# Transformer block: gated delta and differential attention heads, then squared-ReLU MLP

A Trainium2 kernel in Tile, and a series of changes to it. Each change is traced through the code, then its result is given.

The kernel projects 512 tokens by `w_in`, runs eight gated-delta heads in pairs (`delta_proj`, `delta_tail`, `delta_scan`) and four differential-attention heads, and applies `w_o`, an MLP of 8192 hidden features and a final norm. Matrix operands of the projections and the MLP are split into a `hi` and a `lo` part and multiplied by three matmuls; most blocks of the MLP use seven-product block multiplication, with factors stored in `fscr` and read back by `recall`. Generators are advanced in turn by `weave`, `staggered` and `next`, so the order of the code interleaves several phases. Tiles share a fixed number of slots per tag in `bp` and PSUM banks under "acc" and "s". Tracked reads and writes of tiles order the engines and the DMAs.

## The inputs

The reference program's inputs, by name, type and shape:

~~~text
x: float32 [1, 512, 2048]
attn_norm: float32 [1, 2048]
w_in: float32 [1, 2048, 7184]
conv_w: float32 [1, 4, 3072]
a_log: float32 [1, 8]
dt_bias: float32 [1, 8]
dn_norm: float32 [1, 128]
lambda_q1: float32 [1, 128]
lambda_k1: float32 [1, 128]
lambda_q2: float32 [1, 128]
lambda_k2: float32 [1, 128]
df_norm: float32 [1, 256]
rel_bias: float32 [32, 4]
w_o: float32 [1, 2048, 2048]
mlp_norm: float32 [1, 2048]
w_up: float32 [1, 2048, 8192]
w_down: float32 [1, 8192, 2048]
final_norm: float32 [2048]
~~~

## The kernel

This version passes the check below. Parts that the changes do not touch are left out, as marked.

~~~python
import math
from contextlib import ExitStack, nullcontext
from itertools import chain
import numpy as np
import concourse.bass as bass
import concourse.tile as tile
from concourse import mybir
from concourse._compat import with_exitstack
from concourse.masks import make_identity
F32 = mybir.dt.float32
F32R = mybir.dt.float32r
AF = mybir.ActivationFunctionType
ALU = mybir.AluOpType
AX = mybir.AxisListType.X
P = 128
S = 512
NT = S // P
D = 2048
KD = D // P
NH = 8
NF = 4
DFF = 8192
NB = 32
NEG = -1.0e30
@with_exitstack
def hybrid_block(ctx: ExitStack, tc: tile.TileContext, x, attn_norm, w_in, conv_w, a_log, dt_bias,
# ... lines 27 to 29 left out
    V, A, G, T = nc.vector, nc.scalar, nc.gpsimd, nc.tensor
    cp = ctx.enter_context(tc.tile_pool(name="cp", bufs=1))
    mp = ctx.enter_context(tc.tile_pool(name="mp", bufs=1))
    bp = ctx.enter_context(tc.tile_pool(name="bp", bufs=1))
    dp = ctx.enter_context(tc.tile_pool(name="dp", bufs=1, space=bass.MemoryType.DRAM))
    ps = ctx.enter_context(tc.tile_pool(name="ps", bufs=1, space=bass.MemoryType.PSUM))
    BUFS = {"p": 10, "x": 2, "w": 8, "m": 2, "u": 16, "raw": 9, "hi": 3, "lo": 3}
    uid = [0]
    def big(tag, shape, dt=F32, nm=None):
        uid[0] += 1
        return bp.tile(shape, dt, tag=tag, bufs=BUFS[tag], name=f"{nm or tag}_{uid[0]}")
    def small(n, nm="sm", dt=F32):
        uid[0] += 1
        return mp.tile([P, n], dt, tag=f"small{n}", bufs=8, name=f"{nm}_{uid[0]}")
    def acc():
        uid[0] += 1
        return ps.tile([P, 512], F32, tag="acc", bufs=4, name=f"acc_{uid[0]}")
    def bank():
        uid[0] += 1
        return ps.tile([P, 512], F32, tag="s", bufs=4, name=f"s_{uid[0]}")
    sps = bank
    def flat(t):
        return t.rearrange("p c s -> p (c s)")
    def quad(t):
        return t.rearrange("p (c s) -> p c s", c=NT)
    def sumsq(src, col, on_act):
        junk = big("m", [P, 512], nm="junk")
        if on_act:
            return A.activation(junk, src, AF.Square, accum_out=col)
        else:
            return V.scalar_tensor_tensor(junk, src, 1.0, src, op0=ALU.mult, op1=ALU.mult, accum_out=col)
    floor = {}
    ident = cp.tile([P, P], F32, name="ident")
    make_identity(nc, ident)
    ones = cp.tile([P, P], F32, name="ones")
    G.memset(ones, 1.0)
    upper = cp.tile([P, P], F32, name="upper")
    G.affine_select(upper, ones, [[1, P]], ALU.is_ge, 0.0, base=0, channel_multiplier=-1)
    slow = cp.tile([P, P], F32, name="slow")
    G.affine_select(slow, ones, [[-1, P]], ALU.is_gt, 0.0, base=0, channel_multiplier=1)
    flip = cp.tile([P, P], F32, name="flip")
    G.affine_select(flip, ones, [[1, P]], ALU.is_equal, 0.0, base=-(P - 1), channel_multiplier=1)
    mhalf = cp.tile([P, 16], F32, name="mhalf")
    G.memset(mhalf, -0.5)
    vec = cp.tile([P, 135], F32, name="vec")
    nc.sync.dma_start(out=vec, in_=cols)
    cw = cp.tile([P, 96], F32, name="cw")
    V.tensor_scalar(cw, vec[:, 39:135], 0.5, None, op0=ALU.mult)
    g_attn, g_mlp, g_dn = vec[:, 0:16], vec[:, 16:32], vec[:, 32:33]
    g_df = cp.tile([P, 2], F32, name="g_df")
    lam_init = 0.8 - 0.6 * math.exp(-0.3 * 0)
    V.tensor_scalar(g_df, vec[:, 33:35], 1.0 - lam_init, None, op0=ALU.mult)
    alb = cp.tile([P, 16], F32, name="alb")
    A.dma_start(out=alb[:, 0:8], in_=bass.AP(a_log.tensor, a_log.offset, [[0, P], [1, 8]]))
    A.dma_start(out=alb[:, 8:16], in_=bass.AP(dt_bias.tensor, dt_bias.offset, [[0, P], [1, 8]]))
    ea = cp.tile([P, 8], F32, name="ea")
    A.activation(ea, alb[:, 0:8], AF.Exp)
    lp = cp.tile([P, 2], F32, name="lp")
# ... lines 88 to 91 left out
    le = cp.tile([P, 2], F32, name="le")
    A.activation(le, plam[:, 0:2], AF.Exp)
    lam = cp.tile([P, 1], F32, name="lam")
    V.scalar_tensor_tensor(lam, le[:, 0:1], lam_init, le[:, 1:2], op0=ALU.add, op1=ALU.subtract)
    def behind(name):
        return tc.issue_after(floor[name].ins) if name in floor else nullcontext()
    def rsqrt(dst, src, n, scale, eps):
        t = small(n, "rs")
        r = V.tensor_scalar(t, src, scale, eps, op0=ALU.mult, op1=ALU.add)
        G.tensor_tensor(dst, t, mhalf[:, 0:n], op=ALU.pow)
        return r
    def load_w(src, shape, chain=True, tag="raw"):
        raw = big(tag, [P, int(np.prod(shape[1:]))])
        with tc.issue_after(last_load[0].ins) if last_load[0] else nullcontext():
            d = nc.sync.dma_start(out=raw.rearrange("p (k n) -> p k n", k=shape[1]), in_=src)
        if chain:
            last_load[0] = d
        return raw
    last_load = [None]
    def parts(raw, k, tags=("hi", "lo")):
        n = raw.shape[1]
        hi, lo = (big(t, [P, n], F32R) for t in tags)
        with behind("square"):
            A.activation(hi, raw, AF.Copy)
        with behind("mean"):
            floor["lo"] = V.tensor_sub(lo, raw, hi.bitcast(F32))
        return tuple(z.rearrange("p (k n) -> p k n", k=k) for z in (hi, lo))
    def split(src, shape, tags=("hi", "lo"), tag="raw"):
        return parts(load_w(src, shape, tag=tag), shape[1], tags)
    def split_rows(psrc, scale):
        u = big("u", [P, 2, 512], F32R)
        hi, lo = u[:, 0, :], u[:, 1, :]
        if scale is None:
            A.activation(hi, psrc, AF.Copy)
            V.tensor_sub(lo, psrc, hi.bitcast(F32))
        else:
            A.activation(hi, psrc, AF.Identity, scale=scale)
            V.scalar_tensor_tensor(lo, psrc, scale, hi.bitcast(F32), op0=ALU.mult, op1=ALU.subtract)
        return hi, lo
# ... lines 131 to 150 left out
    def rms_cols(ss, n, eps):
        tot = small(n, "tot")
        V.tensor_reduce(tot, ss.rearrange("p (n q) -> p n q", n=n), axis=AX, op=ALU.add)
        rs = small(n, "rstd")
        floor["last mean"] = rsqrt(rs, tot, n, 1.0 / D, eps)
        return rs
    def cols_steps(po, w, col, act, parts_=1, tag="raw"):
        for u in range(2):
            hi, lo = split(w[u * 1024:(u + 1) * 1024, col:col + P].rearrange("(k p) n -> p k n", p=P), [P, 8, P], tag=tag)
            for j in range(8):
                k = u * 8 + j
                ah, al = act[k]
                T.matmul(po, lhsT=hi[:, j, :], rhs=ah, start=k == 0, stop=False)
                T.matmul(po, lhsT=hi[:, j, :], rhs=al, start=False, stop=False)
                T.matmul(po, lhsT=lo[:, j, :], rhs=ah, start=False, stop=k == KD - 1)
                if (j + 1) % (8 // parts_) == 0:
                    yield
    def rows_steps(po, w, col, n, act, ks=range(KD), by_token=0, done=None, ready=()):
        per = max(j for j in range(1, 1024 // n + 1) if len(ks) % j == 0)
        held = []
        def three(t, k, bh, bl):
            ah, al = act(k) if callable(act) else act[k]
            o = po[t][:, 0:n]
            st = slice(t * P, (t + 1) * P)
            T.matmul(o, lhsT=ah[:, st], rhs=bh, start=k == 0, stop=False)
            T.matmul(o, lhsT=ah[:, st], rhs=bl, start=False, stop=False)
            T.matmul(o, lhsT=al[:, st], rhs=bh, start=False, stop=k == KD - 1)
# ... lines 178 to 193 left out
        if held:
            for t in range(NT):
# ... lines 196 to 198 left out
                yield
    def run(g, n=None):
        for i, _ in enumerate(g):
            if n is not None and i + 1 >= n:
                return
    def weave(steps, *streams):
        for _ in steps:
            for g in streams:
                next(g, None)
    def staggered(*streams):
        live, step = list(streams), 0
        while live:
            for e in list(live):
                if step >= e[0] and next(e[1], live) is live:
                    live.remove(e)
            step += 1
            yield
    W = w_in[0]
    C_Z, C_DQ, C_DK, C_DV = 3072, 4112, 5136, 6160
    xraw, uT, first_z = [], [], []
    for u in range(KD // 2):
        xraw.append(load_w(xt[u * 256:(u + 1) * 256, :].rearrange("(k p) n -> p k n", p=P), [P, 2, 512], tag="w"))
        if u < 2:
            first_z.append(load_w(W[u * 256:(u + 1) * 256, C_Z:C_Z + 384].rearrange("(k p) n -> p k n", p=P), [P, 2, 384]))
    def scaled_rows(src, scale):
        u = big("u", [P, 2, 512], F32R)
        hi, lo = u[:, 0, :], u[:, 1, :]
        A.activation(hi, src, AF.Identity, scale=scale)
        V.scalar_tensor_tensor(lo, src, scale, hi.bitcast(F32), op0=ALU.mult, op1=ALU.subtract)
        return hi, lo
    def u_of(k):
        if k not in u_made:
            k0 = k - k % 2
            for i in range(2):
                u_made[k0 + i] = scaled_rows(xraw[k0 // 2][:, i * 512:(i + 1) * 512], g_attn[:, k0 + i:k0 + i + 1])
            if k0 == 0:
                first_z[:] = [parts(z, 2) for z in first_z]
        return u_made[k]
    u_made = {}
    rsx = cp.tile([P, 2, NT], F32, name="rsx")
    rsh = cp.tile([P, NT], F32, name="rsh")
    rrow = cp.tile([P, 512], F32, name="rrow")
# ... lines 241 to 259 left out
    szscr = [dp.tile([P, 1024], F32, name=f"szscr_{i}") for i in range(NH // 2)]
    yscr = [dp.tile([P, 1024], F32, name=f"yscr_{i}") for i in range(KD // 2)]
    sz = [big("w", [P, 2, NT, P], nm="sz") for _ in range(4)]
    ab = cp.tile([P, NT, 16], F32, name="ab")
# ... lines 264 to 281 left out
    NS = NH * NT
    beta = cp.tile([P, NH, NT], F32, name="beta")
    gg = cp.tile([P, NH, NT], F32, name="gg")
    bv = ab[:, :, 0:8].rearrange("p t h -> p h t")
    av = ab[:, :, 8:16].rearrange("p t h -> p h t")
    def s32(nm):
        uid[0] += 1
        return mp.tile([P, NH, NT], F32, tag="s32", bufs=6, name=f"{nm}_{uid[0]}")
# ... lines 290 to 313 left out
    dec = cp.tile([P, 3, NH, NT], F32, name="dec")
    gc = cp.tile([P, NS], F32, name="gc")
    gcscr = dp.tile([NS, P], F32, name="gcscr")
# ... lines 317 to 324 left out
    gcT = cp.tile([NS, P], F32, name="gcT")
    V.tensor_copy(gcT, pg[0:NS, 0:P])
    nc.sync.dma_start(out=gcscr, in_=gcT)
    rb = cp.tile([P, NF], F32, name="rb")
# ... lines 329 to 337 left out
    rscr = dp.tile([NF, 383], F32, name="rscr")
    A.dma_start(out=rscr, in_=brow)
    def conv_silu(po, tile_i, dst):
        z = big("x", [P, 2, 512], nm="cv")
        c, th = z[:, 0, :], z[:, 1, :]
        V.tensor_mul(th, po, rrow)
        A.activation(c, th, AF.Identity, scale=cw[:, 72 + tile_i:73 + tile_i])
        for sft in (1, 2, 3):
            j = 3 - sft
            V.scalar_tensor_tensor(c[:, sft:], th[:, 0:512 - sft], cw[:, 24 * j + tile_i:24 * j + tile_i + 1],
                                   c[:, sft:], op0=ALU.mult, op1=ALU.add)
        A.activation(th, c, AF.Tanh)
        V.scalar_tensor_tensor(dst, quad(th), 1.0, quad(c), op0=ALU.add, op1=ALU.mult)
    def bc(col, n=P):
        return col.unsqueeze(2).to_broadcast([P, NT, n])
    def b4(nm, tag="w"):
        return big(tag, [P, 8, P], nm=nm)
    def half(i):
        return slice(4 * i, 4 * i + 4)
    def delta_proj(b, st):
        st.update(b=b, heads=(2 * b, 2 * b + 1), kq=[])
        for i, hd in enumerate(st["heads"]):
            for a, off in ((0, 1024), (1, 0), (2, 2048)):
                po = acc()
                yield from cols_steps(po, W, off + hd * P, uT, 2)
                if a == 0:
                    st["kq"].append(b4("kq", "p").rearrange("p (c a) s -> p c a s", a=2))
                if a == 2 and i == 0:
                    st["vT"] = b4("vT", "p")
                dst = st["vT"][:, half(i), :] if a == 2 else st["kq"][i][:, :, a, :]
                conv_silu(po, (8, 0, 16)[a] + hd, dst)
    def delta_tail(st):
        h0, kq, vT = st["heads"][0], st["kq"], st["vT"]
        hs = slice(h0, h0 + 2)
        dm, pT = b4("dm", "p"), b4("pT", "p")
        kdec = b4("kdec")
        nrm = small(16, "nrm")
        for i, z, op in ((0, dm, ALU.max), (1, pT, ALU.min)):
            nc.sync.dma_start(out=flat(z), in_=bass.AP(gcscr.tensor, gcscr.offset + 4 * h0 * P, [[0, P], [1, 8 * P]]))
            for n in range(8):
                V.tensor_scalar(z[:, n, :], z[:, n, :], gc[:, 4 * h0 + n:4 * h0 + n + 1], 0.0, op0=ALU.subtract, op1=op)
            A.activation(flat(z), flat(z), AF.Exp, scale=2.0 * i - 1.0)
            if i == 0:
                G.affine_select(z, z, [[0, 8], [-1, P]], ALU.is_gt, 0.0, base=0, channel_multiplier=1)
            else:
                G.affine_select(z, z, [[0, 8], [1, P]], ALU.is_ge, 0.0, base=0, channel_multiplier=-1)
            pk, pq = sps(), sps()
            junk = big("x", [P, 2, P], nm="junk")
            for a, pp in ((0, pk), (1, pq)):
                for c in range(NT):
                    T.transpose(pp[:, c * P:(c + 1) * P], kq[i][:, c, a, :], ident)
            for a, pp in ((0, pk), (1, pq)):
                for c in range(NT):
                    n = 8 * a + 4 * i + c
                    A.activation(junk[:, a, :], pp[:, c * P:(c + 1) * P], AF.Square, accum_out=nrm[:, n:n + 1])
            V.tensor_tensor(kdec[:, half(i), :], quad(pk), bc(dec[:, 1, h0 + i, :]), op=ALU.mult)
            yield
        rn = small(16, "rn")
# ... lines 396 to 399 left out
        bkn, bkn2, nbe = (small(8, n) for n in ("bkn", "bkn2", "nbe"))
        with behind("lo"):
            V.tensor_mul(bkn, bt, kn)
            V.tensor_mul(bkn2, bkn, kn)
            V.scalar_tensor_tensor(nbe, bkn2, -1.0, dec[:, 0, hs, :].rearrange("p h t -> p (h t)"), op0=ALU.mult, op1=ALU.mult)
        for i in range(2):
            pw = sps()
            for c in range(NT):
                T.transpose(pw[:, c * P:(c + 1) * P], vT[:, 4 * i + c, :], ident)
            V.tensor_tensor(vT[:, half(i), :], quad(pw), bc(bkn[:, half(i)]), op=ALU.mult)
        rsqrt(qn, nrm[:, 8:16], 8, 1.0, 1e-6)
        yield
        for i in range(2):
            for c2 in range(2):
                pq = sps()
                n = 4 * i + 2 * c2
                for e in range(2):
                    c = 2 * c2 + e
                    T.matmul(pq[:, e * 256:(e + 1) * 256], lhsT=kq[i][:, c, 0, :],
                             rhs=kq[i][:, c, :, :].rearrange("p a s -> p (a s)"), start=True, stop=True)
                    V.scalar_tensor_tensor(dm[:, n + e, :], pq[:, e * 256:e * 256 + P], bkn2[:, n + e:n + e + 1],
                                           dm[:, n + e, :], op0=ALU.mult, op1=ALU.mult)
                V.tensor_tensor(pT[:, n:n + 2, :], pq.rearrange("p (a b s) -> p a b s", a=2, b=2)[:, :, 1, :],
                                pT[:, n:n + 2, :], op=ALU.mult)
        mscr = dp.tile([8, 8, 16, 16], F32, name=f"mscr_{h0}")
        tscr = dp.tile([8, 8, 16, 16], F32, name=f"tscr_{h0}")
        for g in range(8):
            nc.sync.dma_start(out=mscr[:, g].rearrange("c r s -> r c s"), in_=dm[16 * g:16 * g + 16, :, 16 * g:16 * g + 16])
        L = big("m", [P, 256], nm="L")
        for q in range(2):
            nc.sync.dma_start(out=L[64 * q:64 * q + 64, :], in_=mscr.rearrange("c g r s -> (c g) (r s)"))
        V.memset(L[:, 0:256:17], -1.0)
        Lv = L.rearrange("p (r s) -> p r s", r=16)
        work = big("m", [P, 3, 128], nm="X")
        X = work[:, 0, :].rearrange("p (r s) -> p r s", r=8)
        G.memset(X, 0.0)
        for q in range(2):
            G.memset(work[64 * q:64 * q + 64, 0, 8 * q:8 * q + 120:17], 1.0)
        for c in range(14, -1, -1):
            n = 16 - c
            tmp = work[:, 1 + c % 2, 0:8 * n].rearrange("p (r s) -> p r s", r=8)
            V.tensor_tensor(tmp, X[:, :, c:16], Lv[:, c:16, c].unsqueeze(1).to_broadcast([P, 8, n]), op=ALU.mult)
            V.tensor_reduce(X[:, :, c:c + 1], tmp, axis=AX, op=ALU.add, negate=True)
        tw = tscr.rearrange("c g (q r) s -> q (c g) (r s)", q=2)
        for q in range(2):
            nc.sync.dma_start(out=tw[q], in_=work[64 * q:64 * q + 64, 0, :])
        st.update(dm=dm, pT=pT, kdec=kdec, tscr=tscr, nbe=nbe, qn=qn)
        yield
    def delta_scan(st):
        heads, kq, vb, dm, pT, kdec, tscr, nbe, qn = (st[k] for k in ("heads", "kq", "vT", "dm", "pT", "kdec", "tscr", "nbe", "qn"))
        t0 = b4("t0")
        G.memset(t0, 0.0)
        for g in range(8):
            nc.sync.dma_start(out=t0[16 * g:16 * g + 16, :, 16 * g:16 * g + 16], in_=tscr[:, g].rearrange("c r s -> r c s"))
        for _ in range(2):
            yield
        ut = b4("ut")
        V.transpose(flat(ut), flat(t0))
        R = b4("R")
        yield
        blocks = [(n, slice(32 * b, 32 * b + 32)) for n in range(8) for b in range(4)]
        for i in range(2):
            pr = sps()
            for n, d in blocks[16 * i:16 * i + 16]:
                T.matmul(pr[d, n % 4 * 32:n % 4 * 32 + 32], lhsT=dm[d, n, d], rhs=ut[d, n, d], start=True, stop=True)
            A.activation(R[:, half(i), 0:32], pr[:, 0:128].rearrange("p (c s) -> p c s", c=NT), AF.Copy)
        yield
        for i in range(2):
            pr = sps()
            for n, d in blocks[16 * i:16 * i + 16]:
                T.matmul(pr[d, n % 4 * 32:n % 4 * 32 + 32], lhsT=t0[d, n, d], rhs=R[d, n, 0:32], start=True, stop=True)
            for b in range(4):
                A.activation(ut[32 * b:32 * b + 16, half(i), 32 * b + 16:32 * b + 32],
                             pr[32 * b:32 * b + 16, 0:128].rearrange("p (c s) -> p c s", c=NT)[:, :, 16:32], AF.Copy, scale=-1.0)
        V.transpose(flat(t0), flat(ut))
        yield
        R = b4("R")
        for i in range(2):
            pr = sps()
            for c in range(NT):
                n = 4 * i + c
                for a in range(2):
                    b0, b1 = 64 * a, 64 * a + 32
                    T.matmul(pr[b0:b0 + 32, c * 32:(c + 1) * 32], lhsT=dm[b1:b1 + 32, n, b0:b0 + 32], rhs=ut[b1:b1 + 32, n, b1:b1 + 32], start=True, stop=True)
            for a in range(2):
                b0 = 64 * a
                A.activation(R[b0:b0 + 32, half(i), 0:32], pr[b0:b0 + 32, 0:128].rearrange("p (c s) -> p c s", c=NT), AF.Copy)
        yield
        for i in range(2):
            pr = sps()
            for c in range(NT):
                n = 4 * i + c
                for a in range(2):
                    b0 = 64 * a
                    T.matmul(pr[b0:b0 + 32, c * 32:(c + 1) * 32], lhsT=t0[b0:b0 + 32, n, b0:b0 + 32], rhs=R[b0:b0 + 32, n, 0:32], start=True, stop=True)
            for a in range(2):
                b0 = 64 * a
                A.activation(ut[b0:b0 + 32, half(i), b0 + 32:b0 + 64], pr[b0:b0 + 32, 0:128].rearrange("p (c s) -> p c s", c=NT), AF.Copy, scale=-1.0)
        yield
        t1, R2 = t0, R
        for i in range(2):
            pt1 = sps()
            for c in range(NT):
                T.transpose(pt1[0:64, c * 64:(c + 1) * 64], ut[0:64, 4 * i + c, 0:64], ident[0:64, 0:64])
            A.activation(t1[0:64, half(i), 0:64], pt1[0:64, 0:256].rearrange("p (c s) -> p c s", c=NT), AF.Copy)
            pr = sps()
            for c in range(NT):
                T.matmul(pr[0:64, c * 64:(c + 1) * 64], lhsT=dm[:, 4 * i + c, 0:64], rhs=ut[:, 4 * i + c, 64:128], start=True, stop=True)
            A.activation(R2[0:64, half(i), 0:64], pr[0:64, 0:256].rearrange("p (c s) -> p c s", c=NT), AF.Copy)
        yield
        for i in range(2):
            pr = sps()
            for c in range(NT):
                T.matmul(pr[0:64, c * 64:(c + 1) * 64], lhsT=t1[0:64, 4 * i + c, 0:64], rhs=R2[0:64, 4 * i + c, 0:64], start=True, stop=True)
            A.activation(ut[0:64, half(i), 64:128], pr[0:64, 0:256].rearrange("p (c s) -> p c s", c=NT), AF.Copy, scale=-1.0)
        o = t0
        yield
        oss, q2 = small(8, "oss"), small(8, "q2")
        V.tensor_mul(q2, qn, qn)
        V.tensor_scalar(q2, q2, 1.0 / P, None, op0=ALU.mult)
        qr = small(8, "qr")
        V.tensor_mul(qr, qn, rsx.rearrange("p a t -> p (a t)"))
        state = [None, None]
        for c in range(NT):
            if c == NT - 1:
                z = big("w", [P, 1024], nm="z")
                nc.sync.dma_start(out=z, in_=szscr[st["b"]])
                z = z.rearrange("p (a t s) -> p a t s", a=2, t=NT)
            w = b4("scan")
# ... lines 529 to 588 left out
    def attn_cols(hd, st):
        for a, c0 in (("k", C_DK), ("q", C_DQ)):
            for m in range(2):
                po = acc()
                yield from cols_steps(po, W, c0 + (2 * hd + m) * P, uT, 2)
                if m == 0:
                    st[a] = big("p", [P, 2, 512], nm="d" + a)
                V.scalar_tensor_tensor(st[a][:, m, :], po, 1.0 if a == "k" else P ** -0.5, rrow, op0=ALU.mult, op1=ALU.mult)
    def attn_values(pair, vt):
        po = [acc() for _ in range(NT)]
        yield from rows_steps(po, W, C_DV + pair * 512, 512, uT)
        for t in range(NT):
            if t % 2 == 0:
                vh = big("p", [P, 2, 512], F32R, nm="dvh")
                vl = big("p" if pair else "x", [P, 2, 512], F32R, nm="dvl")
            hi, lo = vh[:, t % 2, :], vl[:, t % 2, :]
            A.activation(hi, po[t], AF.Identity, scale=rsx[:, 0, t:t + 1])
            V.scalar_tensor_tensor(lo, po[t], rsx[:, 0, t:t + 1], hi.bitcast(F32), op0=ALU.mult, op1=ALU.subtract)
            vt.append((hi, lo))
    def attention(hd, st, vt, keep=None):
        voff = hd % 2 * 256
        qT, kT = st["q"], st["k"]
# ... lines 611 to 638 left out
        def weights(i):
            nk = (i + 1) * P
            pt = sps()
            for kb in range(i + 1):
                T.transpose(pt[:, kb * P:(kb + 1) * P], blk[i]["e"][:, 0, kb * P:(kb + 1) * P], ident)
            z = big("w", [P, 2, 512], F32R, nm="at")
            A.activation(z[:, 0, 0:nk], pt[:, 0:nk], AF.Copy)
            V.tensor_sub(z[:, 1, 0:nk], pt[:, 0:nk], z[:, 0, 0:nk].bitcast(F32))
            blk[i]["z"] = z
# ... lines 648 to 664 left out
        for f, i in ((logits, 0), (logits, 1), (weights, 0), (logits, 2), (weights, 1), (values, 0), (logits, 3),
# ... lines 666 to 668 left out
            while ready:
                ot, rstd = ready.pop()
                with behind("lo"):
                    V.tensor_scalar(ot, ot, rstd, None, op0=ALU.mult)
        yield
        yt = big("w", [P, 2, 512], nm="yt")
        for f in range(2):
            py = sps()
            for i in range(NT):
                T.transpose(py[:, i * P:(i + 1) * P], on[:, i, f * P:(f + 1) * P], ident)
            A.activation(yt[:, f, :], py, AF.Identity, scale=g_df[:, f:f + 1])
        if keep is None:
            nc.sync.dma_start(out=yscr[NH // 2 + hd], in_=flat(yt))
        else:
            keep.append(yt)
        yield
    def rel_bias_tiles():
        hank = big("m", [P, 2, 512], nm="hank")
        with tc.issue_after(last_load[0].ins):
            nc.sync.dma_start(out=hank.rearrange("p i (a b) -> p (i a) b", a=2),
                              in_=bass.AP(rscr.tensor, rscr.offset, [[1, P], [383, NF], [1, 256]]))
        bias = big("p", [P, NF, 256], nm="bias")
        for i in range(2):
            pb = bank()
            T.matmul(pb, lhsT=flip, rhs=hank[:, i, :], start=True, stop=True)
            V.tensor_copy(bias[:, 2 * i:2 * i + 2, :].rearrange("p a b -> p (a b)"), pb)
        return bias
# ... lines 696 to 704 left out
    weave(attn_cols(1, df[1]), scan)
    bias = rel_bias_tiles()
    last_y = []
    att = staggered((0, scan), (9, attention(0, df[0], dv[0])), (21, attention(1, df[1], dv[0])),
                    (33, attention(2, df[2], dv[1])), (48, attention(3, df[3], dv[1], last_y)))
    weave(chain(attn_values(1, dv[1]), attn_cols(2, df[2]), attn_cols(3, df[3])), att)
    def pair_of(src, tag):
        z = big(tag, [P, 2, 2, 256], F32R, nm="op")
        A.activation(z[:, 0], src, AF.Copy)
        V.tensor_sub(z[:, 1], src, z[:, 0].bitcast(F32))
        return z
    fscr = {}
    def keep(b, name, src):
        z = pair_of(src, "w")
        fscr[b, name] = dp.tile([P, 1024], F32, name=f"f_{name}_{b}")
        G.dma_start(out=fscr[b, name], in_=z.bitcast(F32).rearrange("p a k s -> p (a k s)"))
    def negated_less(out, a, b):
        V.scalar_tensor_tensor(out, a, -1.0, b, op0=ALU.mult, op1=ALU.subtract)
    def seven_steps(b, left):
        a11, a21, a12, a22 = left[0][:, 0], left[0][:, 1], left[1][:, 0], left[1][:, 1]
        z = big("m", [P, 2, 2, 256], nm="s12")
        s1, s2 = z[:, 0], z[:, 1]
        keep(b, "a11", a11)
        yield
        keep(b, "a12", a12)
        V.tensor_sub(s1, a21, a22)
        yield
        keep(b, "s1", s1)
        negated_less(s2, s1, a11)
        yield
        keep(b, "s2", s2)
        yield
        negated_less(s1, s2, a12)
        keep(b, "s4", s1)
        yield
        keep(b, "a22", a22)
        V.tensor_add(s2, a11, a21)
        yield
        keep(b, "s3", s2)
        yield
    def four_steps(b, left):
        for j in range(2):
            for i in range(2):
                keep(b, f"a{i + 1}{j + 1}", left[j][:, i])
                yield
    def recall(b, name):
        tag = ("w" if name in ("a12", "a22") else "u") if b < NBLK - 1 else ("w" if name in ("a12", "a22") else "p")
        z = big(tag, [P, 2, 2, 256], F32R, nm="fac")
        with tc.issue_after(last_load[0].ins):
            last_load[0] = nc.sync.dma_start(out=z.bitcast(F32).rearrange("p a k s -> p (a k s)"), in_=fscr[b, name])
        return z[:, 0], z[:, 1]
    def sums(out, a, b):
        return [lambda o=o, x1=x1, x2=x2: V.tensor_add(o, x1, x2) for o, x1, x2 in zip(out, a, b)]
    def product(bank, facs, wts, first, last_, beside=()):
        for n, ((ah, al), raw) in enumerate(zip(facs, wts)):
            bh, bl = parts(raw, 2)
            if beside:
                beside[n]()
            for k in range(2):
                for t in range(2):
                    st = slice(t * P, (t + 1) * P)
                    head, tail = first and n == 0 and k == 0, last_ and n == len(facs) - 1 and k == 1
                    T.matmul(bank[t], lhsT=ah[:, k, st], rhs=bh[:, k, :], start=head, stop=False, skip_group_check=True)
                    T.matmul(bank[t], lhsT=ah[:, k, st], rhs=bl[:, k, :], start=False, stop=False, skip_group_check=True)
                    T.matmul(bank[t], lhsT=al[:, k, st], rhs=bh[:, k, :], start=False, stop=tail, skip_group_check=True)
    def block_steps(bs, f, p, w, rows, touch):
        def srcs(i, j):
            c0 = 1024 * j + 512 * p
            return [w[512 * b + 256 * i:512 * b + 256 * i + 256, c0:c0 + 512] for b in bs]
        def quarter(i, j, tags=("raw",) * 3):
            return [load_w(z.rearrange("(k p) n -> p k n", p=P), [P, 2, 512], tag=t) for z, t in zip(srcs(i, j), tags)]
        def factor(name):
            if name not in f:
                f[name] = [recall(b, name) for b in bs]
            return f[name]
        def add(bank, half, cg, op=ALU.add):
            for t in range(2):
                touch(2 * half + t, cg)
                dst = rows[2 * half + t][cg]
                if op == ALU.add:
                    V.tensor_add(dst, bank[t], dst)
                else:
                    V.tensor_sub(dst, dst, bank[t])
        t1 = quarter(0, 0)
        fa = factor("a11")
        X = [acc(), acc()]
        product(X, fa, t1, True, False)
# ... lines 792 to 794 left out
        b12 = quarter(0, 1)
        fa = factor("a12")
        Y = [bank(), bank()]
        product(Y, fa, t4, True, True, sums(t1, t1, b12))
# ... lines 799 to 802 left out
        Z = [bank(), bank()]
# ... lines 804 to 812 left out
        Y = [bank(), bank()]
# ... lines 814 to 821 left out
    def mix(k):
        if k not in mixT:
            k0 = k - k % 2
            if k0 == KD - 2:
                yt = last_y[0]
            else:
                yt = load_w(yscr[k0 // 2].rearrange("p (k n) -> p k n", k=2), [P, 2, 512]).rearrange("p (k n) -> p k n", k=2)
            for i in range(2):
                mixT[k0 + i] = split_rows(yt[:, i, :], None)
        return mixT[k]
    h = [[None] * 4 for _ in range(NT)]
    ss = small(16, "ss")
    def residual(cgp, po):
        xr = [load_w(x[0, 2 * i * P:2 * (i + 1) * P, cgp * 512:(cgp + 1) * 512].rearrange("(t p) n -> p t n", p=P), [P, 2, 512])
              for i in range(2)]
        def one(t):
            if cgp % 2 == 0:
                z = big("p", [P, 2, 512], nm="h")
                h[t][cgp], h[t][cgp + 1] = z[:, 0, :], z[:, 1, :]
            floor["last add"] = V.tensor_add(h[t][cgp], po[t], xr[t // 2][:, (t % 2) * 512:(t % 2 + 1) * 512])
            floor["last square"] = sumsq(h[t][cgp], ss[:, 4 * t + cgp:4 * t + cgp + 1], True)
        return one
# ... lines 844 to 861 left out
    def finish(t):
        one(t)
        rstd.append(rms_cols(ss[:, 4 * t:4 * t + 4], 1, 1e-6))
    run(rows_steps(po, w_o[0], 3 * 512, 512, mix, by_token=4, done=finish))
    NBLK = DFF // 512
    def up_unit(u):
        return split(w_up[0, u * 256:(u + 1) * 256, 0:512].rearrange("(k p) n -> p k n", p=P), [P, 2, 512])
    first = up_unit(0)
    floor.update({n: floor["last " + n] for n in ("add", "square", "mean")}, sum=floor["last square"])
    hscr = [dp.tile([P, 2, 512], F32, name=f"hscr_{i}") for i in range(8)]
    uh, uf = [], [[], []]
    for q in range(4):
        rq = []
        for t in range(NT):
            if t % 2 == 0:
                z = big("w", [P, 2, 512], nm="un")
            if t % 2:
                with behind("square" if q else "sum"):
                    A.activation(z[:, t % 2, :], h[t][q], AF.Copy, scale=rstd[t])
            else:
                with behind("mean" if q else "add"):
                    V.tensor_scalar(z[:, t % 2, :], h[t][q], rstd[t], None, op0=ALU.mult)
            rq.append(z[:, t % 2, :])
        for k in range(4 * q, 4 * q + 4):
            pt = bank()
            for t in range(NT):
                T.transpose(pt[:, t * P:(t + 1) * P], rq[t][:, (k % 4) * P:(k % 4 + 1) * P], ident)
            z = big("u", [P, 2, 2, 256], F32R, nm="uh")
            pv, sc = pt.rearrange("p (i s) -> p i s", i=2), g_mlp[:, k:k + 1]
            A.activation(z[:, :, 0, :], pv, AF.Identity, scale=sc)
            V.scalar_tensor_tensor(z[:, :, 1, :], pv, sc, z[:, :, 0, :].bitcast(F32), op0=ALU.mult, op1=ALU.subtract)
            uh.append(z)
            if k % 2 == 0:
                uf[k // 8].append(big("w", [P, 2, 2, 256], nm="uf"))
            A.activation(uf[k // 8][k % 8 // 2][:, k % 2], pv, AF.Identity, scale=sc)
    for cg in range(4):
        for t in range(NT):
            G.dma_start(out=hscr[2 * cg + t // 2][:, t % 2, :], in_=h[t][cg])
    def half_tile():
        return big("w", [P, 2, 2, 256], nm="hf")
    def up_first():
        po = [acc() for _ in range(4)]
        for u in range(KD // 2):
            hi, lo = up_unit(u) if u else first
            for j in range(2):
                k = 2 * u + j
                ah, al = uh[k][:, :, 0, :], uh[k][:, :, 1, :]
                for c in range(4):
                    st = slice(c * P, (c + 1) * P)
                    T.matmul(po[c], lhsT=hi[:, j, st], rhs=ah, start=k == 0, stop=False)
                    T.matmul(po[c], lhsT=hi[:, j, st], rhs=al, start=False, stop=False)
                    T.matmul(po[c], lhsT=lo[:, j, st], rhs=ah, start=False, stop=k == KD - 1)
        floor.clear()
        run(u_factors())
        left = []
        for j in range(2):
            z = half_tile()
            for k in range(2):
                r = big("m", [P, 512], nm="relu")
                A.activation(r, po[2 * j + k], AF.Relu)
                A.activation(z[:, :, k, :], r.rearrange("p (i s) -> p i s", i=2), AF.Square)
            left.append(z)
        return left
    fu = {n: [None] * 8 for n in ("a11", "a12", "a22", "s1", "s2", "s3", "s4")}
    def u_factors():
        for q in range(4):
            xb, xa = uf[0][q], uf[1][q]
            a11, a21, a12, a22 = xa[:, :, 0, :], xa[:, :, 1, :], xb[:, :, 0, :], xb[:, :, 1, :]
            z = big("m", [P, 2, 2, 256], nm="s12")
            s1, s2 = z[:, 0], z[:, 1]
            def put(n, src, tag):
                o = big(tag, [P, 2, 2, 256], F32R, nm="u" + n)
                A.activation(o[:, :, 0, :], src, AF.Copy)
                V.tensor_sub(o[:, :, 1, :], src, o[:, :, 0, :].bitcast(F32))
                for i in range(2):
                    fu[n][2 * q + i] = o[:, i]
            V.tensor_sub(s1, a21, a22)
            put("s1", s1, "p")
            negated_less(s2, s1, a11)
            put("s2", s2, "p")
            negated_less(s1, s2, a12)
            put("s4", s1, "x" if q < 2 else "p")
            V.tensor_add(a21, a11, a21)
            for i in range(2):
                k = 2 * q + i
                fu["a11"][k], fu["a12"][k], fu["a22"][k] = uh[8 + k][:, 0], uh[k][:, 0], uh[k][:, 1]
                o = uh[8 + k][:, 1]
                A.activation(o[:, 0, :], a21[:, i, :], AF.Copy)
                V.tensor_sub(o[:, 1, :], a21[:, i, :], o[:, 0, :].bitcast(F32))
                fu["s3"][k] = o
            yield
    def up_product(bank, name, wts, first, last_, beside=()):
        for n, raw in enumerate(wts):
            bh, bl = parts(raw, 4)
            if beside:
                beside[n]()
            for j in range(4):
                k = 4 * n + j
                ah, al = fu[name][k][:, 0, :], fu[name][k][:, 1, :]
                for c in range(2):
                    dst, st = bank[:, c * 256:(c + 1) * 256], slice(c * P, (c + 1) * P)
                    head, tail = first and k == 0 and c == 0, last_ and k == 7
                    T.matmul(dst, lhsT=bh[:, j, st], rhs=ah, start=head, stop=False, skip_group_check=True)
                    T.matmul(dst, lhsT=bh[:, j, st], rhs=al, start=False, stop=False, skip_group_check=True)
                    T.matmul(dst, lhsT=bl[:, j, st], rhs=ah, start=False, stop=tail, skip_group_check=True)
    def up_steps(b, left):
        def srcs(i, j):
            r0, c0 = 1024 * (1 - i), 512 * b + 256 * j
            return [w_up[0, r0 + 512 * n:r0 + 512 * n + 512, c0:c0 + 256] for n in range(2)]
        def quarter(i, j):
            return [load_w(z.rearrange("(k p) n -> p k n", p=P), [P, 4, 256]) for z in srcs(i, j)]
        def squared_relu(dst, sign=1.0):
            A.activation(dst, dst, AF.Relu, scale=sign)
            A.activation(dst, dst, AF.Square)
        flat2 = lambda z: z.rearrange("p k s -> p (k s)")
# ... lines 977 to 981 left out
        X = acc()
        up_product(X, "a11", t1, True, False)
        A.activation(x1, X, AF.Copy)
        yield
        t4 = quarter(1, 0)
        b12 = quarter(0, 1)
        Y = bank()
        up_product(Y, "a12", t4, True, True, sums(t1, t1, b12))
        V.tensor_add(c11, Y, x1)
        squared_relu(c11)
        yield
        b22 = quarter(1, 1)
        Z = bank()
        up_product(Z, "s1", t1, True, False, sums(t1, t1, b22))
        A.activation(p5, Z, AF.Copy)
        yield
        up_product(X, "s2", t1, False, False, sums(t4, t4, t1))
        A.activation(u2, X, AF.Copy)
        yield
        Y = bank()
        up_product(Y, "a22", t4, True, True, sums(b12, b12, b22))
        A.activation(d4, Y, AF.Copy)
        yield
        up_product(Z, "s4", b22, False, True)
# ... lines 1006 to 1014 left out
    left = up_first()
    for b in range(1, NBLK):
        fac, nxt = seven_steps(b - 1, left), []
        for _ in up_steps(b, nxt):
            next(fac, None)
        run(fac)
        left = nxt
    last_fac = four_steps(NBLK - 1, left)
    hb = []
    for i in range(8):
        z = big("p", [P, 2, 512], nm="hb")
        hb.append(z)
    h = [[hb[2 * cg + t // 2][:, t % 2, :] for cg in range(4)] for t in range(NT)]
    def back(t, cg):
        i = 2 * cg + t // 2
        if i in waiting:
            waiting.remove(i)
            with tc.issue_after(last_load[0].ins):
                last_load[0] = nc.sync.dma_start(out=hb[i], in_=hscr[i])
    waiting = set(range(8))
    for b in range(0, NBLK - 1, 3):
        f = {}
        for p in range(2):
            down = block_steps([b, b + 1, b + 2], f, p, w_down[0], h, back)
            if p == 1 and b == NBLK - 4:
                break
            for _ in down:
                next(last_fac, None)
    fac = []
    wts = {}
    def plain_steps(t):
        for cg in range(4):
            po = bank()
            for j in range(2):
                if (cg, j) not in wts:
                    if not fac:
                        fac.extend([[recall(NBLK - 1, f"a{i + 1}{j + 1}") for i in range(2)] for j in range(2)])
                    r0 = 512 * (NBLK - 1) + 256 * j
                    wts[cg, j] = split(w_down[0, r0:r0 + 256, cg * 512:(cg + 1) * 512].rearrange("(k p) n -> p k n", p=P),
                                       [P, 2, 512], (("hi", "lo"), ("x", "x"))[j] if cg == 3 else ("u", "u"))
                bh, bl = wts[cg, j]
                ah, al = fac[j][t // 2]
                st = slice((t % 2) * P, (t % 2 + 1) * P)
                for k in range(2):
                    T.matmul(po, lhsT=ah[:, k, st], rhs=bh[:, k, :], start=j == 0 and k == 0, stop=False)
                    T.matmul(po, lhsT=ah[:, k, st], rhs=bl[:, k, :], start=False, stop=False)
                    T.matmul(po, lhsT=al[:, k, st], rhs=bh[:, k, :], start=False, stop=j == 1 and k == 1)
            V.tensor_add(h[t][cg], po, h[t][cg])
            yield
    steps = [plain_steps(t) for t in range(NT)]
    for i in range(7):
        next(down)
        if i > 2:
            next(steps[0])
    for _ in down:
        pass
    gfin = []
    for i in range(2):
        z = big("raw", [P, 2, 512], nm="gfin")
        with tc.issue_after(last_load[0].ins):
            nc.sync.dma_start(out=flat(z), in_=bass.AP(final_norm.tensor, final_norm.offset + i * 1024, [[0, P], [1, 1024]]))
        gfin += [z[:, 0, :], z[:, 1, :]]
    for t in range(NT):
        run(steps[t])
        ss = small(4, "ss")
        for q in range(4):
            sumsq(h[t][q], ss[:, q:q + 1], True)
            if q < 3:
                V.tensor_mul(h[t][q], h[t][q], gfin[q])
        rs = rms_cols(ss, 1, 1e-6)
        for q in range(4):
            if q == 3:
                V.scalar_tensor_tensor(h[t][q], h[t][q], rs, gfin[q], op0=ALU.mult, op1=ALU.mult)
            elif q == 1:
                V.tensor_scalar(h[t][q], h[t][q], rs, None, op0=ALU.mult)
            else:
                A.activation(h[t][q], h[t][q], AF.Copy, scale=rs)
            nc.sync.dma_start(out=out[0, t * P:(t + 1) * P, q * 512:(q + 1) * 512], in_=h[t][q])
def _onehot():
    import math as m
    oh = np.zeros((128, 383), np.float32)
    for t in range(383):
        rel = 255 - t
        if rel < 0:
            oh[32, t] = 1.0
            continue
        b = rel if rel < 16 else min(31, 16 + int(m.log(rel / 16) / m.log(8) * 16))
        oh[b, t] += 1.0
        oh[31, t] -= 1.0
    return oh
_INS = ['x', 'attn_norm', 'w_in', 'conv_w', 'a_log', 'dt_bias', 'dn_norm', 'lambda_q1', 'lambda_k1',
        'lambda_q2', 'lambda_k2', 'df_norm', 'rel_bias', 'w_o', 'mlp_norm', 'w_up', 'w_down', 'final_norm']
def kernel(**inputs):
# ... lines 1108 to 1111 left out
    for name in _INS + ["onehot", "xt", "cols"]:
# ... lines 1113 to 1123 left out
        args.append(nc.dram_tensor(f"in_{name}_dram", a.shape, mybir.dt.from_np(a.dtype), kind="ExternalInput").ap())
    args.append(nc.dram_tensor("out_0_dram", (1, S, D), F32, kind="ExternalOutput").ap())
# ... lines 1126 to 1130 left out
~~~

## The check

Each version is built for the chip and then run in the instruction-level simulator with its race detector on. The run must end, and the outputs must be finite and agree with the reference within bounds. A version can fail by a data race (a PSUM bank conflict among them), a semaphore race, a deadlock, NaN or inf, wrong values, a read of memory that it has not written, or a refusal by the build. The simulator fills memory that was never written with NaN and refuses most reads of bytes that still belong to an earlier tile. Tile gives a tile its slot at its first write; tiles of one tag take their slots in the order in which the code first writes them, while other ready work may be reordered; a deadlock over slots is found when the kernel is built.

## Change 1, to the kernel above

~~~diff
--- before.py
+++ after.py
@@ -457,22 +457,6 @@
         V.transpose(flat(ut), flat(t0))
         R = b4("R")
         yield
-        blocks = [(n, slice(32 * b, 32 * b + 32)) for n in range(8) for b in range(4)]
-        for i in range(2):
-            pr = sps()
-            for n, d in blocks[16 * i:16 * i + 16]:
-                T.matmul(pr[d, n % 4 * 32:n % 4 * 32 + 32], lhsT=dm[d, n, d], rhs=ut[d, n, d], start=True, stop=True)
-            A.activation(R[:, half(i), 0:32], pr[:, 0:128].rearrange("p (c s) -> p c s", c=NT), AF.Copy)
-        yield
-        for i in range(2):
-            pr = sps()
-            for n, d in blocks[16 * i:16 * i + 16]:
-                T.matmul(pr[d, n % 4 * 32:n % 4 * 32 + 32], lhsT=t0[d, n, d], rhs=R[d, n, 0:32], start=True, stop=True)
-            for b in range(4):
-                A.activation(ut[32 * b:32 * b + 16, half(i), 32 * b + 16:32 * b + 32],
-                             pr[32 * b:32 * b + 16, 0:128].rearrange("p (c s) -> p c s", c=NT)[:, :, 16:32], AF.Copy, scale=-1.0)
-        V.transpose(flat(t0), flat(ut))
-        yield
         R = b4("R")
         for i in range(2):
             pr = sps()
~~~

The change removes from `delta_scan` the stage that joins 16-wide blocks into 32-wide ones, with its matmuls, its copies into `ut` and its second transpose into `t0`, and leaves the 16-wide substitution as printed. Two things are to be checked: whether `t0` and `ut` hold whole 32-wide inverses when the next stage reads them, and whether the first `R`, now never written, leaves the "w" slots in order.

`tscr` is `[8, 8, 16, 16]`, and the loads fill only `t0[16 * g:16 * g + 16, :, 16 * g:16 * g + 16]`; `G.memset(t0, 0.0)` supplies the rest. In every 32-wide diagonal square of `t0`, rows 16–31 by columns 0–15 are therefore zero. `V.transpose(flat(ut), flat(t0))` works in 32×32 blocks, as the Trainium skill's page on VectorE says, so `ut` has zeros at rows 0–15, columns 16–31.

The next stage reads `ut[b1:b1 + 32, n, b1:b1 + 32]` and `t0[b0:b0 + 32, n, b0:b0 + 32]` as whole inverses. `dm` is kept strictly below the diagonal, so its lower-left 16×16 square holds key products, and the inverse needs minus T22·L21·T11 there. That term is absent for all 8 chunks, and the products for 64 and 128 columns build on it.

The first `R` gets no write, so it takes no slot; the second is written at `R[b0:b0 + 32, half(i), 0:32]` before the matmul reads it. That place is sound. Everything stays finite, and tokens 16–31 of each 32 lose their correction from the first 16.

Verdict: it gives wrong values.

Result: the version gave wrong values.

~~~text
output 0 (1, 512, 2048): relative error 5.454e-02 (under 2e-2 is asked for); farthest at (0, 32, 440): 7.96332311630249 for 6.350497722625732
~~~

## Change 2, to the kernel above

~~~diff
--- before.py
+++ after.py
@@ -421,57 +421,41 @@
                                            dm[:, n + e, :], op0=ALU.mult, op1=ALU.mult)
                 V.tensor_tensor(pT[:, n:n + 2, :], pq.rearrange("p (a b s) -> p a b s", a=2, b=2)[:, :, 1, :],
                                 pT[:, n:n + 2, :], op=ALU.mult)
-        mscr = dp.tile([8, 8, 16, 16], F32, name=f"mscr_{h0}")
-        tscr = dp.tile([8, 8, 16, 16], F32, name=f"tscr_{h0}")
-        for g in range(8):
-            nc.sync.dma_start(out=mscr[:, g].rearrange("c r s -> r c s"), in_=dm[16 * g:16 * g + 16, :, 16 * g:16 * g + 16])
-        L = big("m", [P, 256], nm="L")
-        for q in range(2):
-            nc.sync.dma_start(out=L[64 * q:64 * q + 64, :], in_=mscr.rearrange("c g r s -> (c g) (r s)"))
-        V.memset(L[:, 0:256:17], -1.0)
-        Lv = L.rearrange("p (r s) -> p r s", r=16)
-        work = big("m", [P, 3, 128], nm="X")
+        mscr = dp.tile([8, 4, 32, 32], F32, name=f"mscr_{h0}")
+        tscr = dp.tile([8, 4, 32, 32], F32, name=f"tscr_{h0}")
+        for b in range(4):
+            nc.sync.dma_start(out=mscr[:, b].rearrange("c r s -> r c s"), in_=dm[32 * b:32 * b + 32, :, 32 * b:32 * b + 32])
+        L = big("m", [P, 1024], nm="L")
+        for r in range(4):
+            nc.sync.dma_start(out=L[32 * r:32 * r + 32, :], in_=mscr.rearrange("c b r s -> (c b) (r s)"))
+        V.memset(L[:, 0:1024:33], -1.0)
+        Lv = L.rearrange("p (r s) -> p r s", r=32)
+        work = big("m", [P, 4, 256], nm="X")
         X = work[:, 0, :].rearrange("p (r s) -> p r s", r=8)
         G.memset(X, 0.0)
-        for q in range(2):
-            G.memset(work[64 * q:64 * q + 64, 0, 8 * q:8 * q + 120:17], 1.0)
-        for c in range(14, -1, -1):
-            n = 16 - c
+        for r in range(4):
+            G.memset(X[32 * r:32 * r + 32].rearrange("p r s -> p (r s)")[:, 8 * r:8 * r + 232:33], 1.0)
+        for c in range(30, -1, -1):
+            n = 32 - c
             tmp = work[:, 1 + c % 2, 0:8 * n].rearrange("p (r s) -> p r s", r=8)
-            V.tensor_tensor(tmp, X[:, :, c:16], Lv[:, c:16, c].unsqueeze(1).to_broadcast([P, 8, n]), op=ALU.mult)
+            V.tensor_tensor(tmp, X[:, :, c:32], Lv[:, c:32, c].unsqueeze(1).to_broadcast([P, 8, n]), op=ALU.mult)
             V.tensor_reduce(X[:, :, c:c + 1], tmp, axis=AX, op=ALU.add, negate=True)
-        tw = tscr.rearrange("c g (q r) s -> q (c g) (r s)", q=2)
-        for q in range(2):
-            nc.sync.dma_start(out=tw[q], in_=work[64 * q:64 * q + 64, 0, :])
+        tw = tscr.rearrange("c b (q r) s -> q (c b) (r s)", q=4)
+        for r in range(4):
+            nc.sync.dma_start(out=tw[r], in_=X[32 * r:32 * r + 32].rearrange("p r s -> p (r s)"))
         st.update(dm=dm, pT=pT, kdec=kdec, tscr=tscr, nbe=nbe, qn=qn)
         yield
     def delta_scan(st):
         heads, kq, vb, dm, pT, kdec, tscr, nbe, qn = (st[k] for k in ("heads", "kq", "vT", "dm", "pT", "kdec", "tscr", "nbe", "qn"))
         t0 = b4("t0")
         G.memset(t0, 0.0)
-        for g in range(8):
-            nc.sync.dma_start(out=t0[16 * g:16 * g + 16, :, 16 * g:16 * g + 16], in_=tscr[:, g].rearrange("c r s -> r c s"))
-        for _ in range(2):
+        for b in range(4):
+            nc.sync.dma_start(out=t0[32 * b:32 * b + 32, :, 32 * b:32 * b + 32], in_=tscr[:, b].rearrange("c r s -> r c s"))
+        for _ in range(4):
             yield
         ut = b4("ut")
         V.transpose(flat(ut), flat(t0))
         R = b4("R")
-        yield
-        blocks = [(n, slice(32 * b, 32 * b + 32)) for n in range(8) for b in range(4)]
-        for i in range(2):
-            pr = sps()
-            for n, d in blocks[16 * i:16 * i + 16]:
-                T.matmul(pr[d, n % 4 * 32:n % 4 * 32 + 32], lhsT=dm[d, n, d], rhs=ut[d, n, d], start=True, stop=True)
-            A.activation(R[:, half(i), 0:32], pr[:, 0:128].rearrange("p (c s) -> p c s", c=NT), AF.Copy)
-        yield
-        for i in range(2):
-            pr = sps()
-            for n, d in blocks[16 * i:16 * i + 16]:
-                T.matmul(pr[d, n % 4 * 32:n % 4 * 32 + 32], lhsT=t0[d, n, d], rhs=R[d, n, 0:32], start=True, stop=True)
-            for b in range(4):
-                A.activation(ut[32 * b:32 * b + 16, half(i), 32 * b + 16:32 * b + 32],
-                             pr[32 * b:32 * b + 16, 0:128].rearrange("p (c s) -> p c s", c=NT)[:, :, 16:32], AF.Copy, scale=-1.0)
-        V.transpose(flat(t0), flat(ut))
         yield
         R = b4("R")
         for i in range(2):
~~~

The change widens the substitution in `delta_tail` to 32-wide blocks, drops the stage over `blocks` from `delta_scan`, and waits four yields instead of two. Two things are to be checked: whether `X` and `tscr` deliver the full 32-wide inverses that the next stage reads from `t0` and `ut`, and whether the first `R`, now never written, leaves the order of the "w" slots sound.

`mscr` is `[8, 4, 32, 32]`; each of four groups of 32 partitions in `L` gets all 32 blocks (8 chunks × 4), 1024 values each, with -1 at stride 33. Group `r` holds rows 8r to 8r+7 of each inverse in `X`: the ones stand at 8r + 33i for i = 0 to 7, inside `8 * r:8 * r + 232:33`. The loop runs `c` from 30 to 0 and sets column `c` to itself minus the sum over later columns; the product needs at most 8 × 32 = 256 values, the width of a `work` plane. `tw[r]` puts eight rows per group back, and the loads place each 32×32 block in `t0`. `V.transpose` works in 32×32 blocks, so `ut` holds each transpose, and the next stage reads complete inverses.

The first `R` is never written and so takes no "w" slot. The second follows `t0` and `ut`; its rows at 0 and 64 are written in columns 0:32 before the matmul reads them. Four yields and one make five, equal to two plus the three formerly there, so `weave` and `staggered` advance the scan equally far.

Verdict: it passes the check.

Result: the version passed the check.

## Change 3, on top of change 2

~~~diff
--- before.py
+++ after.py
@@ -701,7 +701,8 @@
     def keep(b, name, src):
         z = pair_of(src, "w")
         fscr[b, name] = dp.tile([P, 1024], F32, name=f"f_{name}_{b}")
-        G.dma_start(out=fscr[b, name], in_=z.bitcast(F32).rearrange("p a k s -> p (a k s)"))
+        E = nc.sync if b < NBLK - 2 else G
+        E.dma_start(out=fscr[b, name], in_=z.bitcast(F32).rearrange("p a k s -> p (a k s)"))
     def negated_less(out, a, b):
         V.scalar_tensor_tensor(out, a, -1.0, b, op0=ALU.mult, op1=ALU.subtract)
     def seven_steps(b, left):
@@ -732,8 +733,7 @@
                 keep(b, f"a{i + 1}{j + 1}", left[j][:, i])
                 yield
     def recall(b, name):
-        tag = ("w" if name in ("a12", "a22") else "u") if b < NBLK - 1 else ("w" if name in ("a12", "a22") else "p")
-        z = big(tag, [P, 2, 2, 256], F32R, nm="fac")
+        z = big("w" if name in ("a12", "a22") else "u", [P, 2, 2, 256], F32R, nm="fac")
         with tc.issue_after(last_load[0].ins):
             last_load[0] = nc.sync.dma_start(out=z.bitcast(F32).rearrange("p a k s -> p (a k s)"), in_=fscr[b, name])
         return z[:, 0], z[:, 1]
~~~

The change issues the `keep` stores from `nc.sync` for all but the last two blocks, and makes `recall` place the last block's `a11` and `a21` under "u". Two things are to be checked: whether the stores on `nc.sync` can always proceed among the loads issued there, and whether the sixteen "u" slots suffice for these recalls, the tiles in `wts` and the factors still in `f`.

A `keep` store waits for `A.activation` and `V.tensor_sub` in `pair_of`; their sources, `left` or the sums in an "m" tile, are written earlier in the code. Its `z` needs a "w" slot as before the change, and the earlier stores that free such slots stand ahead of it in the queue. A load ahead of it waits for a "raw" slot: `t1`, `t4`, `b12` and `b22` take two tiles each, 8 of 9, and are read by `parts` and `sums`. `up_product` reads `fu`, which lies in SBUF, so no load there waits for a store behind it. `recall` reads `fscr[b, name]` later and waits for that store's completion through the tracked tile.

`seven_steps` keeps seven factors; five go under "u", 15 tiles for three blocks. Plain steps start at `i` = 3, when at most three factors remain: 9 + 2 recalls + 4 `wts` = 15. At `i` = 4 it is at most 6 + 2 + 8 = 16. At `i` = 5 it is at most 3 + 2 + 12 = 17. The seventeenth, `lo` of `wts[2, 1]`, waits for the seventh `down` step, whose factor is in `f` and whose weights split under "hi" and "lo". That step runs and frees three slots.

Verdict: it passes the check.

Result: the version passed the check.

## Change 4, on top of change 3

~~~diff
--- before.py
+++ after.py
@@ -733,7 +733,8 @@
                 keep(b, f"a{i + 1}{j + 1}", left[j][:, i])
                 yield
     def recall(b, name):
-        z = big("w" if name in ("a12", "a22") else "u", [P, 2, 2, 256], F32R, nm="fac")
+        tag = ("w" if name in ("a12", "a22") else "u") if b < NBLK - 1 else ("w" if name in ("a12", "a22") else "p")
+        z = big(tag, [P, 2, 2, 256], F32R, nm="fac")
         with tc.issue_after(last_load[0].ins):
             last_load[0] = nc.sync.dma_start(out=z.bitcast(F32).rearrange("p a k s -> p (a k s)"), in_=fscr[b, name])
         return z[:, 0], z[:, 1]
~~~

The change makes `recall` place the last block's `a11` and `a21` under "p" again, while other recalls keep their tags. Two things are to be checked: whether the ten "p" slots can hold both recalls beside the eight `hb` tiles, and whether the "u" slots can serve the `hi` and `lo` tiles of `wts` while `block_steps` still holds factors in `f`.

The ten "p" slots are held during the up phase by `fu`: four `s1`, four `s2` and two `s4` tiles. Their readers, the `up_product` calls, all stand before the `hb` loop, so those slots come free. The eight `hb` tiles are then first written by the loads in `back` and stay to the end as `h`. `recall` for block 15 adds `a11` and `a21`: 8 + 2 = 10, which `BUFS["p"]` gives. `a12` and `a22` go under "w", two beside the six that `f` holds there, 8 of 8; `gfin` goes under "raw".

Under "u", `f` holds five of the seven kept factors for three blocks, 15 tiles. `plain_steps` first runs at `i` = 3, after four of the seven `down` steps, with at most three factors unread. Each of its first three steps adds four `wts` tiles, so the totals are at most 9 + 4 = 13, 6 + 8 = 14 and 3 + 12 = 15. At `i` = 6 no factor remains, and `cg == 3` splits under "hi", "lo" and "x". The twelve `wts` tiles stay for `steps[1]` to `steps[3]`, and 16 slots cover every point.

Verdict: it passes the check.

Result: the version passed the check.

## Change 5, on top of change 2

~~~diff
--- before.py
+++ after.py
@@ -909,7 +909,7 @@
     fu = {n: [None] * 8 for n in ("a11", "a12", "a22", "s1", "s2", "s3", "s4")}
     def u_factors():
         for q in range(4):
-            xb, xa = uf[0][q], uf[1][q]
+            xa, xb = uf[0][q], uf[1][q]
             a11, a21, a12, a22 = xa[:, :, 0, :], xa[:, :, 1, :], xb[:, :, 0, :], xb[:, :, 1, :]
             z = big("m", [P, 2, 2, 256], nm="s12")
             s1, s2 = z[:, 0], z[:, 1]
@@ -928,8 +928,8 @@
             V.tensor_add(a21, a11, a21)
             for i in range(2):
                 k = 2 * q + i
-                fu["a11"][k], fu["a12"][k], fu["a22"][k] = uh[8 + k][:, 0], uh[k][:, 0], uh[k][:, 1]
-                o = uh[8 + k][:, 1]
+                fu["a11"][k], fu["a12"][k], fu["a22"][k] = uh[k][:, 0], uh[8 + k][:, 0], uh[8 + k][:, 1]
+                o = uh[k][:, 1]
                 A.activation(o[:, 0, :], a21[:, i, :], AF.Copy)
                 V.tensor_sub(o[:, 1, :], a21[:, i, :], o[:, 0, :].bitcast(F32))
                 fu["s3"][k] = o
~~~

The change exchanges the two halves of the contraction in `u_factors`: `xa` and `xb` swap, and the `uh` tiles behind `a11`, `a12`, `a22` and `s3` swap with them. Two things are to be checked: whether each factor in `fu` meets the `w_up` rows that `srcs` selects for it, and whether every read of `uh[k][:, 1]` by `up_first` precedes its overwrite with `s3`.

`srcs` computes `r0 = 1024 * (1 - i)`, and the diff leaves it alone. `t4 = quarter(1, 0)` therefore loads `w_up` rows 0 to 1023. `up_product(Y, "a12", t4, True, True, sums(t1, t1, b12))` pairs row tile k = 4n + j of it with `fu["a12"][k]`. That entry is now `uh[8 + k][:, 0]`, and `uh[8 + k]` is built from features 1024 + 128k onward. The contraction multiplies feature 1024 + 128k by the weight row of feature 128k. `b12 = quarter(0, 1)` selects rows 1024 to 2047, while `a11` is now `uh[k][:, 0]`, features 0 to 1023. The sums `s1`, `s2` and `s4` come from the same swapped `xa` and `xb`, so all seven products share the wrong pairing.

`up_first` reads both halves of each `uh[k]` in matmuls that stand before `run(u_factors())`, so the writes of `s3` into `uh[k][:, 1]` wait for them. `a22` lies in `uh[8 + k][:, 1]`, which `s3` does not touch. That place is sound, and block 0 is right.

Blocks 1 to 15 of the hidden layer contract features with the wrong weight rows; all stays finite.

Verdict: it gives wrong values.

Result: the version gave wrong values.

~~~text
output 0 (1, 512, 2048): relative error 1.195e+00 (under 2e-2 is asked for); farthest at (0, 161, 1275): -9.939996719360352 for 6.545186996459961
~~~

## Change 6, on top of change 2

~~~diff
--- before.py
+++ after.py
@@ -1035,7 +1035,7 @@
                         fac.extend([[recall(NBLK - 1, f"a{i + 1}{j + 1}") for i in range(2)] for j in range(2)])
                     r0 = 512 * (NBLK - 1) + 256 * j
                     wts[cg, j] = split(w_down[0, r0:r0 + 256, cg * 512:(cg + 1) * 512].rearrange("(k p) n -> p k n", p=P),
-                                       [P, 2, 512], (("hi", "lo"), ("x", "x"))[j] if cg == 3 else ("u", "u"))
+                                       [P, 2, 512], ("x", "x") if cg == 3 and j else ("u", "u"))
                 bh, bl = wts[cg, j]
                 ah, al = fac[j][t // 2]
                 st = slice((t % 2) * P, (t % 2 + 1) * P)
@@ -1048,8 +1048,7 @@
     steps = [plain_steps(t) for t in range(NT)]
     for i in range(7):
         next(down)
-        if i > 2:
-            next(steps[0])
+        next(steps[0 if i < 4 else 1], None)
     for _ in down:
         pass
     gfin = []
~~~

The change moves the `hi` and `lo` of `wts[3, 0]` to tag "u", and advances `plain_steps` from the first of the seven `down` steps, moving on to the second token tile. Two things are to be checked: whether "u" has slots for `wts` while `f` still holds factors that `down` must read, and whether the four "s" banks serve `po` beside `Y` and `Z`.

`seven_steps` keeps seven factors; `recall` puts five under "u", so `f` holds 15 of 16 slots for blocks 12 to 14. At `i` = 0, `down` reads `a11`, which frees three, and the first plain step takes four for `wts[0, 0]` and `wts[0, 1]`: 12 + 4 = 16. At `i` = 1, `down` reads `a12`, a "w" tile, and frees nothing under "u". The second plain step then needs a seventeenth "u" slot for `hi` of `wts[1, 0]`. The four `wts` tiles are kept for `steps[1]` to `steps[3]`, the last two of which run after `down`; the twelve factors wait for later `down` products.

The "s" tag has four banks, first written in code order: `po`, two for `Y`, the second `po`, then `Z`. The adds free the first `po` and `Y`, so the count suffices, but `Z` cannot be written before the second `po`, whose first matmul needs `bh` of `wts[1, 0]`. The product on `Z` keeps its three `hi` tiles, all of that tag, so later products cannot split their weights. No factor is released, and the split of `wts[1, 0]` waits on itself.

Verdict: it deadlocks.

Result: the version deadlocked.

~~~text
DeadlockException: Deadlock detected!
Tile u_2871_19629 (needed by I-19631, InstActivation from kernel.py::115) is waiting for a slot of tag 'u' of pool 'bp' (bufs=16); all of that tag's slots are held by fac_2784_19172, fac_2785_19174, fac_2786_19176, fac_2795_19233, fac_2796_19235, fac_2797_19237, fac_2804_19289, fac_2805_19291, fac_2806_19293, fac_2824_19409, fac_2825_19411, fac_2826_19413, u_2850_19536, u_2851_19537, u_2853_19548, u_2854_19549.
Tile raw_2877_19654 (needed by I-19655, InstDMACopy from kernel.py::106) is waiting for a slot of tag 'raw' of pool 'bp' (bufs=9); all of that tag's slots are held by raw_2833_19467, raw_2834_19469, raw_2835_19471, raw_2858_19565, raw_2859_19567, raw_2860_19569, raw_2870_19627, raw_2873_19639, raw_2876_19652.
[cut]
~~~
